# A change to a kernel

A Trainium2 kernel in raw Bass. Each change is traced through the code before it is run; then its result is given, and at the end why.

## The inputs

From the reference program:

~~~python
D_MODEL = 1024
BATCH = 1
SEQ = 256
DEPTH = 1
DEC_BATCH = 8
DEC_SEQ = 4
PAST_LEN = 2048
PAGE_SIZE = 128
D_MIX = D_MODEL
D_RET = D_MIX // 2
D_MOBA = D_MIX - D_RET
RET_HEADS = 4
RET_DK = D_RET // RET_HEADS
RET_DV = D_RET // RET_HEADS
RET_CHUNK = 128
MOBA_HEADS = 8
MOBA_HD = D_MOBA // MOBA_HEADS
MOBA_BLOCK = 256
MOBA_TOPK = 3
MOBA_Q_BLOCK = 64
N_EXPERTS = 32
TOP_K = 4
D_FF = D_MODEL
SWIGLU_LIMIT = 7.0
SWIGLU_ALPHA = 1.702
ROPE_BASE = 10000.0
EPS = 1e-5
D_IN = 4 * D_RET + 3 * D_MOBA
SPLIT_POINTS = (D_RET, 2 * D_RET, 3 * D_RET, 4 * D_RET, 4 * D_RET + D_MOBA, 4 * D_RET + 2 * D_MOBA)
NEG = -1e30
kernel_name = 'hymba_retention_moba_moe_step'
_drawn_inputs = setup_inputs
def setup_inputs(seed: int = 0) -> dict:
    key = jax.random.key(seed)
    ks = jax.random.split(key, 18)
    f32 = jnp.float32
    n_pages = PAST_LEN // PAGE_SIZE
    n_used = DEC_BATCH * n_pages
    n_phys = n_used + n_used // 4
    def nrm(k, shape, s):
        return jax.random.normal(k, shape, f32) * s
    return {
        'x_prompt': nrm(ks[0], (BATCH, SEQ, D_MODEL), 1.0),
        'x_sample': nrm(ks[1], (DEC_BATCH, DEC_SEQ, D_MODEL), 1.0),
        'cache_k': nrm(ks[2], (DEPTH, n_phys, PAGE_SIZE, MOBA_HEADS, MOBA_HD), 1.0),
        'cache_v': nrm(ks[3], (DEPTH, n_phys, PAGE_SIZE, MOBA_HEADS, MOBA_HD), 1.0),
        'state_ret': nrm(ks[4], (DEPTH, DEC_BATCH, RET_HEADS, RET_DK, RET_DV), 0.3),
        'page_table': jax.random.permutation(ks[5], n_phys)[:n_used].reshape(DEC_BATCH, n_pages).astype(jnp.int32),
        'norm1_g': 1.0 + nrm(ks[6], (DEPTH, D_MODEL), 0.02),
        'w_in': nrm(ks[7], (DEPTH, D_MODEL, D_IN), D_MODEL ** -0.5),
        'ret_norm_g': 1.0 + nrm(ks[8], (DEPTH, D_RET), 0.02),
        'w_out': nrm(ks[9], (DEPTH, D_MIX, D_MODEL), D_MIX ** -0.5),
        'norm2_g': 1.0 + nrm(ks[10], (DEPTH, D_MODEL), 0.02),
        'router_w': nrm(ks[11], (DEPTH, D_MODEL, N_EXPERTS), D_MODEL ** -0.5),
        'router_b': nrm(ks[12], (DEPTH, N_EXPERTS), 0.01),
        'w_gate_up': nrm(ks[13], (DEPTH, N_EXPERTS, D_MODEL, 2 * D_FF), D_MODEL ** -0.5),
        'b_gate_up': nrm(ks[14], (DEPTH, N_EXPERTS, 2 * D_FF), 0.01),
        'w_down': nrm(ks[15], (DEPTH, N_EXPERTS, D_FF, D_MODEL), D_FF ** -0.5),
        'b_down': nrm(ks[16], (DEPTH, N_EXPERTS, D_MODEL), 0.01),
        'final_norm_g': 1.0 + nrm(ks[17], (D_MODEL,), 0.02),
    }
def setup_inputs(seed=0):
    import zlib
    import numpy as np
    out = dict(_drawn_inputs(seed))
    spreads = {}
    factors = {'b_gate_up': 8.0, 'b_down': 8.0, 'final_norm_g': 2.853}
    for name, (base, spread) in spreads.items():
        noise = np.random.default_rng([zlib.crc32(name.encode()), seed]).standard_normal(out[name].shape)
        drawn = base * np.exp(spread * noise) if base else spread * noise
        out[name] = __import__('jax').numpy.asarray(drawn.astype(out[name].dtype))
    for name, factor in factors.items():
        out[name] = (out[name] * factor).astype(out[name].dtype)
    return out
~~~

## The kernel

This version passes the check below. Parts that the changes do not touch are left out, as marked.

~~~python
from contextlib import ExitStack
import numpy as np
import concourse.bass as bass
from concourse import mybir
F32 = mybir.dt.float32
I32 = mybir.dt.int32
U32 = mybir.dt.uint32
ALU = mybir.AluOpType
ACT = mybir.ActivationFunctionType
AXX = mybir.AxisListType.X
P = 128
D = 1024
KC = D // P
LP = 256
NS = 32
SEQS = 8
PAGES = 16
TILES = 3
TOK = LP + NS
COLS = (P, P, NS)
E = 32
F2 = 2048
SLOTS = 64
PAIRS = E // 2
ROUNDS = -(-TOK // SLOTS)
EXTRA = 18
RING = 8
WSLOT = 4096
PLACE = (0, 6, 7, 4, 5, 3, 1, 2)
PARTS = 6
# ... lines 31 to 33 left out
RH = 4
# ... lines 35 to 42 left out
GAMMA = [1.0 - 2.0 ** (-5 - h) for h in range(RH)]
def shape_constants():
    parts = []
    def put(name, a):
        full = np.zeros((P, a.shape[1]), np.float32)
        full[: a.shape[0]] = a
# ... lines 49 to 55 stand in the diff
    ang = [(p.astype(np.float32)[:, None] * inv[None]).astype(np.float32) for p in pos]
# ... lines 57 to 71 left out
    qd = np.zeros((P, TILES * RH))
    kd = np.zeros((P, TILES * RH))
# ... lines 74 to 96 left out
    table, at = {"late": (first_late, 0)}, 0
    for name, a in parts:
        table[name] = (at, a.shape[1])
        at += a.shape[1]
    return table, np.ascontiguousarray(np.concatenate([a for _, a in parts], 1))
class Ring:
    def __init__(self, banks, full, empty):
        self.banks, self.full, self.empty, self.n, self.base = banks, full, empty, 0, 0
    def bank(self):
        return self.banks[self.n % 2]
    def wait_empty(self, pe):
        if self.n >= 2:
            pe.wait_ge(self.empty, self.base + (self.n - 1))
    def filled(self, instruction):
        instruction.then_inc(self.full, 1)
        self.n += 1
        return self.n
    def wait_full(self, eng):
        eng.wait_ge(self.full, self.base + (self.n + 1))
    def emptied(self, instruction):
        instruction.then_inc(self.empty, 1)
        self.n += 1
        return self.n
# ... lines 120 to 124 left out
def build_kernel(nc, t, table, outs):
    with ExitStack() as ctx:
        def sem(name):
            return ctx.enter_context(nc.semaphore(name))
# ... lines 129 to 131 left out
        arena = ctx.enter_context(nc.sbuf_tensor("arena", [P, WORDS], F32))
        psum = ctx.enter_context(nc.psum_tensor("psum", [P, 8, 512], F32))
        def at(start, *dims):
            flat = arena[:, start:start + int(np.prod(dims))]
            if len(dims) == 1:
                return flat
            names = "abcd"[:len(dims)]
            return flat.rearrange(f"p ({' '.join(names)}) -> p {' '.join(names)}",
                                  **dict(zip(names, dims)))
        gate_slot = [at(WSLOT * place, 2, F2) for place in PLACE]
        down_slot = [at(WSLOT * place, 4, D) for place in PLACE]
        win = at(0, 3, KC, 512)
        state = at(12288, SEQS, RH, P)
        DN = 16384
        kt_sb = at(DN, 2, 4 * 512)
# ... lines 147 to 159 stand in the diff
        def const(name):
            a, n = table[name]
            return consts[:, a:a + n]
        ident = const("ident")
        cur = C0 + ncols
        gain = at(cur, 28); cur += 28
        gain_in = at(cur, P); cur += P
        stat = at(cur, 64); cur += 64
# ... lines 168 to 181 stand in the diff
        s_raw = at(SR, 2, PAGES * P)
        Q = cur; cur += 3328
        mq_t = at(Q, 4, TOK)
        mk_t = at(Q + 1152, 4, TOK)
# ... lines 186 to 196 stand in the diff
        pt_own = at(DN + 7936, 2, P)
        out_s0, out_s1 = mv_s, pt_sb[:, 0, :]
        assert cur <= WORDS, cur
        tmp = at(Q, TILES, RH, P)
        sc_p = at(Q + 1536, 2, RH, P)
        st1 = at(Q + 2560, RH, P)
        sc_s = at(Q + 3072, RH, NS)
        qdm = at(HT, RH, SEQS, 36)
        qdm_flat = at(HT, RH, 288)
# ... lines 206 to 240 left out
        before = at(Q + 1114, 2, 64)
# ... lines 242 to 261 left out
        w_out = t["w_out"][0].rearrange("(k p) e -> p k e", p=P)
# ... lines 263 to 270 stand in the diff
        consts_in, tables_in, gains_in, pages_in, router_in = map(sem, (
# ... lines 272 to 280 stand in the diff
        state_in, y_in, fg_in, bias_in = map(sem, ("state_in", "y_in", "fg_in", "bias_in"))
        a_full, a_empty, d_full, d_empty = map(sem, ("a_full", "a_empty", "d_full", "d_empty"))
        act_step, dve_step, pool_step = map(sem, ("act_step", "dve_step", "pool_step"))
        zeroed = sem("zeroed")
# ... lines 285 to 288 left out
        v_used, o_norm = sem("v_used"), sem("o_norm")
        p_bias, p_exp, p_probs = map(sem, ("p_bias", "p_exp", "p_probs"))
        mvs_ready, mk_stored, mv_stored = map(sem, ("mvs_ready", "mk_stored", "mv_stored"))
        rot_done, kdec_ready, qdec_ready, vblk_ready = map(sem, (
            "rot_done", "kdec_ready", "qdec_ready", "vblk_ready"))
# ... lines 294 to 309 left out
        lin_ready, selg_eq, qdm_zero = sem("lin_ready"), sem("selg_eq"), sem("qdm_zero")
# ... lines 311 to 314 left out
        mark = {}
        block = ctx.enter_context(nc.Block())
        def wait_all(engine, marks):
            for semaphore, value in marks:
                engine.wait_ge(semaphore, value)
# ... lines 320 to 338 stand in the diff
            A = Ring((0, 1), a_full, a_empty)
            V = Ring((2, 3), d_full, d_empty)
            mm, tr = nc.tensor.matmul, nc.tensor.transpose
            def transposes(ring, blocks, rows=P):
                ring.wait_empty(pe)
                b = ring.bank()
                col = 0
                for src in blocks:
                    m = src.shape[1]
# ... lines 348 to 387 stand in the diff
            V.wait_empty(pe)
# ... lines 389 to 400 left out
            def sample_part(b):
                pe.wait_ge(win_in[b % 3], 16 * (b // 3 + 1))
                w = win[:, b % 3]
                A.wait_empty(pe)
                for k in range(KC):
                    for j in range(4):
                        last = mm(psum[NS * j:NS * (j + 1), A.bank(), 0:P],
                                  h_t[:, k, LP:TOK], w[:, k, j * P:(j + 1) * P],
                                  start=k == 0, stop=k == KC - 1)
                return A.filled(last)
# ... lines 411 to 478 left out
            mark["z4"] = [(a_empty, n_rk)]
# ... lines 480 to 486 stand in the diff
                pe.wait_ge(own_probs, g + 1)
                V.wait_empty(pe)
                tr(psum[0:NS, V.bank(), 0:P], own_s[:, g, :], ident)
                pe.wait_ge(o_recip, g + 1)
                for s in range(4):
                    last = mm(psum[NS * s:NS * (s + 1), V.bank(), P:P + 1], ident[:, s::4], sm[:, g, 50:51],
                              start=True, stop=True)
                return V.filled(last)
            def values(v, n_pt, n_own=None):
                g, q = v // 4, v % 4
                pe.wait_ge(a_empty, n_pt)
                if q == 0:
                    pe.wait_ge(s_evac, 8)
                    pe.wait_ge(d_empty, n_own)
                    pe.wait_ge(mvs_ready, 1)
# ... lines 502 to 519 stand in the diff
                V.wait_empty(pe)
                heads = HEADS0[4 * u:4 * u + 4] if u < 2 else HEADS1[2 * (u - 2):2 * (u - 2) + 2]
                for n, h in enumerate(heads):
                    r = 64 * (h % 2)
                    tile, w = (0, P) if u < 2 else (1, LP)
                    last = mm(psum[:, V.bank(), n * w:(n + 1) * w],
# ... lines 526 to 535 stand in the diff
            mark["prompt_t"] = [(A.full, A.n), (V.full, V.n)]
            pe.wait_ge(a_empty, A.n)
            pe.wait_ge(d_empty, V.n)
            pe.wait_ge(a_empty, mv)
            for half, ring in ((0, A), (1, V)):
# ... lines 541 to 553 left out
# ... lines 554 to 566 stand in the diff
                for tile, ring in ((0, A), (1, V), (2, sample_ring)):
                    r = COLS[tile]
                    rt.append((ring, transposes(ring, [src[0:r, tile, c, :] for c in range(4)], r)))
            pe.wait_ge(qdec_ready, 1)
# ... lines 571 to 578 stand in the diff
                w = COLS[tile]
                lo = tile * P
                V.wait_empty(pe)
                for h in range(RH):
                    last = mm(psum[0:w, V.bank(), h * w:(h + 1) * w], rk_t[:, h, lo:lo + w],
# ... lines 584 to 590 stand in the diff
                    last = mm(psum[:, ring.bank(), h * P:(h + 1) * P], k_dec[:, tile, h, :],
                              z_rv[:, tile, h * P:(h + 1) * P], start=True, stop=True)
                n = ring.filled(last)
# ... lines 594 to 599 stand in the diff
                              win[:, (7 + half) % 3, k, :], start=k == 4, stop=k == 3,
                              skip_group_check=True)
# ... lines 602 to 852 left out
        def _(act):
            A = Ring((0, 1), a_full, a_empty)
            chain = [0]
            def link(ins):
                chain[0] += 1
                ins.then_inc(act_step, 1)
                act.wait_ge(act_step, chain[0])
            def copy(out, in_, scale=1.0):
                return nc.scalar.activation(out, in_, ACT.Copy, scale=scale)
            def evacuate(out, rows=P, width=512):
                A.wait_full(act)
                A.emptied(copy(out, psum[0:rows, A.bank(), 0:width]))
            def evacuate_sample(out):
                A.wait_full(act)
                for j in range(4):
                    ins = copy(out[:, P * j:P * (j + 1)], psum[NS * j:NS * (j + 1), A.bank(), 0:P])
                A.emptied(ins)
# ... lines 870 to 903 left out
            def evacuate_block(dst, tile=0):
                A.wait_full(act)
                A.emptied(copy(dst[:, tile, :], psum[:, A.bank(), :], scale=stat[:, 6 + tile:7 + tile]))
# ... lines 907 to 910 left out
            def probabilities(g):
# ... lines 912 to 916 left out
                ins.then_inc(probs_ready, 1)
                nc.scalar.activation(own_s[:, g, :], own_s[:, g, :], ACT.Exp,
                                     bias=sm[:, g, 32:33], scale=SCALE,
# ... lines 920 to 926 stand in the diff
            evacuate_block(z[:, 0])
# ... lines 928 to 952 left out
            act.wait_ge(a_empty, A.n)
            copy(mv_s[0:NS, :], z[0:NS, 2, 2, :]).then_inc(mvs_ready, 1)
            evacuate_block(z[:, 0])
            evacuate_scores(4)
# ... lines 957 to 971 stand in the diff
                                           bias=pm[:, 16 + b:17 + b], scale=SCALE,
                                           accum_out=pm[:, 32 + b:33 + b])
            for h in range(MH):
                s = s_prompt[:, 8 + 2 * h:10 + 2 * h, :]
# ... lines 976 to 999 stand in the diff
            evacuate_pt(6)
# ... lines 1001 to 1007 stand in the diff
                                 bias=const("eps")).then_inc(std_ready, 1)
# ... lines 1009 to 1077 left out
        def _(dve):
# ... lines 1079 to 1081 left out
            def link(ins):
                chain[0] += 1
                ins.then_inc(dve_step, 1)
                dve.wait_ge(dve_step, chain[0])
            def evacuate(out, rows=P, width=512):
                V.wait_full(dve)
                V.emptied(v.tensor_copy(out, psum[0:rows, V.bank(), 0:width]))
            def evacuate_sample(out):
                V.wait_full(dve)
                for j in range(4):
                    ins = v.tensor_copy(out[:, P * j:P * (j + 1)], psum[NS * j:NS * (j + 1), V.bank(), 0:P])
                V.emptied(ins)
# ... lines 1094 to 1100 left out
            def evacuate_t(dst, tile):
                w = COLS[tile]
                V.wait_full(dve)
# ... lines 1104 to 1112 stand in the diff
            evacuate_scaled(h_t, P, 0, range(4, 8), gain)
            evacuate_scaled(h_t, P, 1, range(4, 8), gain)
            dve.wait_ge(x_rms, 2)
# ... lines 1116 to 1125 stand in the diff
                    if u >= 2:
                        dve.wait_ge(k_scored, u - 1)
                    v.transpose(kt_sb[:, u % 2, :].rearrange("p (e b r) -> p r e b", e=16, b=32),
                                k_raw[:, u % 4, :]).then_inc(k_trans, 1)
            k_transposes(0, 1)
            q_full, q_n, q_bank = mark["q_sample"]
            dve.wait_ge(q_full, q_n)
# ... lines 1133 to 1138 stand in the diff
                    for u in range(2):
                        dst = qk[32 * s:32 * (s + 1), :, 4 * c + 2 * u:4 * c + 2 * u + 2,
# ... lines 1141 to 1143 left out
            def choose(g):
# ... lines 1145 to 1162 left out
                link(v.reduce_max(w[:, 33:34], w[:, 34:36], axis=AXX))
# ... lines 1164 to 1170 stand in the diff
                ps = psum[:, V.bank(), :].rearrange("p (c s h i) -> p c s h i", c=4, s=4, h=MH)
                for c in range(4):
                    for u in range(2):
                        dst = mix_t[64 * u:64 * (u + 1), 4 + c, LP + 16 * g:LP + 16 * (g + 1)]
                        ins = v.tensor_copy(dst.rearrange("p (s i) -> p s i", s=4),
                                            ps[64 * u:64 * (u + 1), c, :, 2 * c + u, :])
                V.emptied(ins)
            def evacuate_own(g):
                dve.wait_ge(own_probs, g + 1)
                w = sm[:, g, :]
                link(v.reduce_sum(w[:, 49:50], w[:, 40:49], axis=AXX))
                v.reciprocal(w[:, 50:51], w[:, 49:50]).then_inc(o_recip, 1)
                V.wait_full(dve)
                v.tensor_copy(w[:, 51:52], psum[:, V.bank(), P:P + 1])
                V.emptied(v.tensor_copy(pt_own[0:NS, g, :], psum[0:NS, V.bank(), 0:P]))
            k_transposes(1, 20)
            dve.wait_ge(own_full, 1)
# ... lines 1188 to 1196 stand in the diff
                V.wait_full(dve)
                if u < 2:
                    ins = v.tensor_tensor(s_prompt[:, 4 * u:4 * u + 4, :],
# ... lines 1200 to 1210 left out
# ... lines 1211 to 1219 stand in the diff
                            pm[:, 48:56].unsqueeze(2).broadcast_to([P, 8, P]), ALU.mult)
# ... lines 1221 to 1236 stand in the diff
            dve.wait_ge(qdm_zero, 1)
# ... lines 1238 to 1249 left out
            dve.wait_ge(*mark["st1"])
            for h in range(RH):
                ins = v.scalar_tensor_tensor(st2[:, h, :], st1[:, h, :], GAMMA[h] ** P,
# ... lines 1253 to 1258 stand in the diff
                    s = state[:, 4 * half:4 * half + 4, h, :]
# ... lines 1260 to 1272 left out
            link(v.reduce_sum(stat[:, 24:36], tm, axis=AXX))
# ... lines 1274 to 1280 stand in the diff
            dve.wait_ge(std_ready, 1)
# ... lines 1282 to 1492 left out
        def _(pool):
            g_ = nc.gpsimd
            chain = [0]
            def link(ins):
                chain[0] += 1
                ins.then_inc(pool_step, 1)
                pool.wait_ge(pool_step, chain[0])
# ... lines 1500 to 1505 left out
            pool.wait_ge(k_rows_ready, 1)
            for u in range(K_UNITS):
                if u >= 4:
                    pool.wait_ge(k_trans, u - 3)
# ... lines 1510 to 1552 stand in the diff
            pool.dma_start(outs[7][0].rearrange("s h k v -> k (s h) v"),
                           state.rearrange("p s h v -> p (s h) v")).then_inc(state_stored, 16)
# ... lines 1555 to 1564 left out
            link(g_.memset(gates.rearrange("p a b -> p (a b)"), 0.0))
            pool.sem_inc(moe_zero, 1)
        @block.sync
        def _(sp):
            head = table["lane"][0] + 1
            sp.dma_start(consts[:, 0:head], t["shape_consts"][:, 0:head]).then_inc(consts_in, 16)
            sp.dma_start(x_sb[0:NS, 2, :], x_s).then_inc(x_in[2], 16)
            sp.dma_start(x_sb[:, 0, :], x_p[:, 0, :]).then_inc(x_in[0], 16)
            sp.dma_start(gain_in[0:8, :], t["norm1_g"][0].rearrange("(k p) -> k p", p=P)).then_inc(gains_in, 16)
# ... lines 1574 to 1582 stand in the diff
                    sp.wait_ge(*mark[f"block{b - 3}"])
                src = w_in[:, :, 512 * BLOCKS[b]:512 * (BLOCKS[b] + 1)] if b < 7 else \
                    w_out[:, :, 512 * (b - 7):512 * (b - 6)]
                sp.dma_start(win[:, b % 3], src).then_inc(win_in[b % 3], 16)
            def store(prompt, sampled, slot, done):
                sp.dma_start(prompt[0, 0].rearrange("(t p) h d -> p t (h d)", p=P),
                             z[:, slot, 0:2, :]).then_inc(done, 16)
                sp.dma_start(sampled[0].rearrange("s i h d -> (s i) (h d)"),
                             z[0:NS, slot, 2, :]).then_inc(done, 16)
# ... lines 1592 to 1598 stand in the diff
# ... lines 1599 to 1601 left out
# ... lines 1602 to 1623 stand in the diff
                    src, dst = src[256 * part:256 * (part + 1), :], gate_slot[slot]
                else:
                    src = w_dn[e] if isinstance(e, int) else w_dn[bass.ds(e, 1)].rearrange("a d f -> (a d) f")
                    src, dst = src[512 * (part - 4):512 * (part - 3), :], down_slot[slot]
                sp.dma_start(dst, src.rearrange("(p m) n -> p m n", p=P)).then_inc(wt_in[slot], 16)
            def load_turn(t):
# ... lines 1630 to 1636 stand in the diff
            sp.wait_ge(*mark["pt7"])
            sp.wait_ge(y_zero, 1)
# ... lines 1639 to 1645 stand in the diff
# ... lines 1646 to 1708 left out
~~~

## The check

Each version is built for the chip and then run in the instruction-level simulator with its race detector on. The run must end, and the outputs must be finite and agree with the reference within bounds. A version can fail by a data race, a semaphore race, a deadlock, NaN or inf, wrong values, a read of memory that it has not written, or a refusal by the build. The simulator fills memory that was never written with NaN and refuses most reads of bytes that still belong to an earlier tile.

## Change 1, to the kernel above

~~~diff
--- before.py
+++ after.py
@@ -49,7 +49,7 @@
         parts.append((name, full))
     put("ident", np.eye(P))
     put("eps", np.full((P, 1), EPS))
-    put("lane", (np.arange(P) % 32)[:, None])
+    put("lane", np.stack([np.arange(P) % 32, np.arange(P) % 64], 1))
     half = 64
     inv = (np.float32(10000.0) ** (-np.arange(half, dtype=np.float32) / half)).astype(np.float32)
     pos = [np.arange(P), P + np.arange(P), PAGES * P + np.arange(NS) % 4]
@@ -147,13 +147,12 @@
         x_sb = at(DN + 4096, TILES, D)
         pt_prompt = at(DN, 24, P)
         s_prompt = at(12288, 24, P)
-        rot_q = at(DN, TILES, RH, P)
-        rot_k = at(DN + 1536, TILES, RH, P)
-        rq_t = at(DN + 3072, RH, TOK)
-        rk_t = at(DN + 4224, RH, TOK)
+        rq_t = at(DN, RH, TOK)
+        rk_t = at(DN + 1152, RH, TOK)
+        z_rg = at(DN + 3072, TILES, 512)
+        turn_2 = at(DN + 4608, TILES, RH, 64)
         z_rv = at(DN + 5376, TILES, 512)
         q_dec = at(DN + 6912, 2, RH, P)
-        ret_o, sig_g = rot_q, rot_k
         KV = DN + 8192
         C0 = KV + 8192
         consts = at(C0, ncols)
@@ -168,14 +167,17 @@
         own_s = at(cur, 2, NS); cur += 2 * NS
         sm = at(cur, 2, 64); cur += 128
         pm = at(cur, 64); cur += 64
-        page_sb = at(cur, SEQS * PAGES)[0:1].bitcast(I32); cur += SEQS * PAGES
+        page_all = at(cur, SEQS * PAGES).bitcast(I32); cur += SEQS * PAGES
         cmp = at(cur, 2, 8, 8); cur += 128
-        kv = at(KV, 4, 4, 512)
+        v_raw = at(KV, 2, 4, 2 * 512)
         k_raw = at(KV, 4, 4 * 512)
         HT = cur; cur += 2304
         h_t = at(HT, KC, TOK)
         Z = cur; cur += 4608
         z = at(Z, 3, TILES, 512)
+        rot_q = at(Z, TILES, RH, P)
+        rot_k = at(Z + TILES * 512, TILES, RH, P)
+        ret_o, sig_g = rot_q, rot_k
         k_dec = at(Z + 2 * TILES * 512, TILES, RH, P)
         mv_s = at(cur, 512); cur += 512
         SR = cur; cur += 4096
@@ -186,11 +188,12 @@
         qk = at(Q + 2304, 2, 16, NS)
         MX = cur; cur += 2304
         mix_t = at(MX, KC, TOK)
-        gain2_in = at(MX + D + 512, 256)
+        gain2_in = at(SR + 256, 256)
         q_own = at(MX + D, 2, 4, NS)
-        pages_b = at(MX + D + 256, 2, PAGES).bitcast(I32)
-        k_rows = at(MX + D + 288, 2 * PAGES).bitcast(U32)
-        q_t32 = at(MX + D + 320, P)
+        k_rows = at(MX + D + 256, 2 * PAGES).bitcast(U32)
+        v_rows = at(MX + D + 288, SEQS, PAGES // 2).bitcast(U32)
+        turn_1 = at(MX, TILES, RH, 64)
+        q_t32 = at(SR, P)
         o_sb = (at(SR + 1024, 512), mv_s)
         PT = cur; cur += 1024
         pt_sb = at(PT, 2, 512)
@@ -263,8 +266,8 @@
         w_gu = t["w_gate_up"][0]
         w_dn = t["w_down"][0]
         ck = t["cache_k"][0].rearrange("n (b r) h d -> (n b) (r h d)", r=4)
-        cv = t["cache_v"][0].rearrange("n p h d -> n p (h d)")
-        n_phys = cv.shape[0]
+        cv = t["cache_v"][0].rearrange("n (b r) h d -> (n b) (r h d)", r=2)
+        n_phys = cv.shape[0] // 64
         BLOCKS = [4, 5, 6, 0, 1, 2, 3]
         SLOT = [0, 1, 2, 0, 1, 2, 0]
         late_in, st2_stored = sem("late_in"), sem("st2_stored")
@@ -272,9 +275,9 @@
             "consts_in", "tables_in", "gains_in", "pages_in", "router_in"))
         x_in = [sem(f"x_in{i}") for i in range(TILES)]
         win_in = [sem(f"win_in{i}") for i in range(3)]
-        v_in = [sem(f"v_in{i}") for i in range(4)]
+        v_in = [sem(f"v_in{i}") for i in range(2)]
         k_in = [sem(f"k_in{i}") for i in range(4)]
-        v_pages_in = sem("v_pages_in")
+        v_rows_ready = sem("v_rows_ready")
         k_rows_ready, k_trans, k_scored = map(sem, ("k_rows_ready", "k_trans", "k_scored"))
         qt_ready, qk_zero, qk_ready, q_own_ready, o_recip = map(sem, (
             "qt_ready", "qk_zero", "qk_ready", "q_own_ready", "o_recip"))
@@ -320,19 +323,9 @@
         def extra_pairs(engine):
             engine.wait_ge(over_ready, 1)
             return engine.value_load(n_over_i[0:1, 0:1], min_val=0, max_val=EXTRA)
-        def load_pages(engine, seqs, done, cache, g, i, wait):
-            pages = {}
-            for s in seqs:
-                row = page_sb[0:1, bass.ds(i * 4 + PAGES * (4 * g + s), 4)]
-                pages[s] = nc.values_load_multi_w_load_instructions(
-                    row, engines=[engine.engine], min_val=0, max_val=n_phys - 1)[1]
-            for j in range(4):
-                wait(j)
-                for s in seqs:
-                    engine.dma_start(kv[:, j, s, :], cache[bass.ds(pages[s][j], 1)].rearrange("a p n -> p (a n)"))\
-                        .then_inc(done[j], 16)
         K_UNITS = 2 * PAGES
-        UNITS_IN = (3, 3, 3, 3, 3, 4, 3, 3, 4, 3)
+        V_SETS = PAGES
+        UNITS_IN = (3, 3, 3, 3, 3, 4, 3, 3, 4, 3, 0, 0, 0, 0)
         assert sum(UNITS_IN) == K_UNITS
         @block.tensor
         def _(pe):
@@ -348,40 +341,9 @@
                     last = tr(psum[0:m, b, col:col + rows], src, ident[0:rows, 0:rows])
                     col += rows
                 return ring.filled(last)
-            def project(b, after_first=lambda: None):
-                w = win[:, b % 3]
-                pe.wait_ge(win_in[b % 3], 16 * (b // 3 + 1))
-                lhs = h_t
-                marks = []
-                for tile, ring in ((0, A), (1, V)):
-                    ring.wait_empty(pe)
-                    for k in range(KC):
-                        last = mm(psum[:, ring.bank(), :], lhs[:, k, tile * P:(tile + 1) * P],
-                                  w[:, k, :], start=k == 0, stop=k == KC - 1)
-                    marks.append((ring, ring.filled(last)))
-                    if tile == 0:
-                        after_first()
-                ring = V if b % 2 else A
-                ring.wait_empty(pe)
-                for k in range(KC):
-                    for j in range(4):
-                        last = mm(psum[NS * j:NS * (j + 1), ring.bank(), 0:P],
-                                  lhs[:, k, LP:TOK], w[:, k, j * P:(j + 1) * P],
-                                  start=k == 0, stop=k == KC - 1)
-                marks.append((ring, ring.filled(last)))
-                mark[f"block{b}"] = (ring.full, ring.n)
-                mark[f"z{b}"] = [(r.empty, n) for r, n in marks]
-                return marks
             def evacuated(marks):
                 for ring, n in marks:
                     pe.wait_ge(ring.empty, n)
-            def z_transposes(slot, sample_ring, before=()):
-                got = []
-                for tile, ring in ((0, A), (1, V), (2, sample_ring)):
-                    r = COLS[tile]
-                    n = transposes(ring, [z[0:r, slot, tile, c * P:(c + 1) * P] for c in range(4)], r)
-                    got.append((ring, n))
-                return got
             pe.sem_inc(u_read, 1)
             pe.wait_ge(consts_in, 16)
             pe.wait_ge(gains_in, 64)
@@ -480,7 +442,8 @@
             def p_transposes(v):
                 g, q = v // 4, v % 4
                 pe.wait_ge(probs_ready, g + 1)
-                n = transposes(A, [s_raw[:, g, (4 * q + j) * P:(4 * q + j + 1) * P] for j in range(4)])
+                n = transposes(A, [s_raw[:, g, 512 * q + 256 * x + r:512 * q + 256 * (x + 1):2]
+                                   for x in range(2) for r in range(2)])
                 mark[f"pt{v}"] = (a_full, n)
                 return n
             def own_transposes(g):
@@ -502,18 +465,25 @@
                     for s in range(4):
                         mm(psum[NS * s:NS * (s + 1), 6 + g, :], pt_own[0:NS, g, s::4],
                            mv_s[0:NS, :], start=True, stop=False, skip_group_check=True)
-                for j in range(4):
-                    pe.wait_ge(v_in[j], 64 * (v + 1))
-                    for s in range(4):
-                        last = mm(psum[NS * s:NS * (s + 1), 6 + g, :],
-                                  pt_sb[:, v % 2, j * P + s:(j + 1) * P:4],
-                                  kv[:, j, s, :], start=False, stop=q == 3 and j == 3,
-                                  skip_group_check=True)
+                for x in range(2):
+                    pe.wait_ge(v_in[x], 64 * (v + 1))
+                    for r in range(2):
+                        for s in range(4):
+                            j = 2 * x + r
+                            last = mm(psum[NS * s:NS * (s + 1), 6 + g, :],
+                                      pt_sb[:, v % 2, j * P + s:(j + 1) * P:4],
+                                      v_raw[:, x, s, 512 * r:512 * (r + 1)], start=False,
+                                      stop=q == 3 and j == 3, skip_group_check=True)
                     last.then_inc(v_used, 1)
             def o_transposes(g):
                 pe.wait_ge(o_norm, g + 1)
                 n = transposes(V, [o_sb[g][:, c * P:(c + 1) * P] for c in range(4)])
                 mark[f"o_t{g}"] = (d_full, n)
+            prompt_part(5, 0)
+            prompt_part(5, 1)
+            n_rv = sample_part(5)
+            mark["block5"] = (a_full, A.n)
+            mark["z5"] = [(a_empty, n_rv)]
             pt = p_transposes(0)
             po = own_transposes(0)
             for u in range(6):
@@ -526,10 +496,16 @@
                               mq_t[r:r + 64, h // 2, tile * P:(tile + 1) * P],
                               mk_t[r:r + 64, h // 2, 0:w], start=True, stop=True)
                 V.filled(last)
-            rv = project(5, lambda: values(0, pt, po))
+            values(0, pt, po)
+            prompt_part(6, 0)
             pt = p_transposes(1)
             values(1, pt)
+            prompt_part(6, 1)
+            n_rg = sample_part(6)
+            mark["block6"] = (a_full, A.n)
+            mark["z6"] = [(a_empty, n_rg)]
             pt = p_transposes(2)
+            values(2, pt)
             pe.wait_ge(p_probs, 1)
             for u in range(6):
                 n = transposes(V if u % 2 else A, [s_prompt[:, 4 * u + j, :] for j in range(4)])
@@ -554,13 +530,6 @@
                 ring.filled(last)
             mark["prompt_o"] = [(A.full, A.n), (V.full, V.n)]
             prompt_mix = [(A, A.n), (V, V.n)]
-            values(2, pt)
-            pt = p_transposes(3)
-            values(3, pt)
-            pt = p_transposes(4)
-            po = own_transposes(1)
-            project(6, lambda: values(4, pt, po))
-            o_transposes(0)
             pe.wait_ge(rot_done, 2)
             rt = []
             for src, sample_ring in ((rot_q, A), (rot_k, V)):
@@ -571,8 +540,8 @@
             rt.append((A, transposes(A, [q_dec[:, 0, c, :] for c in range(4)])))
             rt.append((V, transposes(V, [q_dec[0:NS, 1, c, :] for c in range(4)], NS)))
             mark["ret_t"] = [(A.full, A.n), (V.full, V.n)]
-            pt = p_transposes(5)
-            values(5, pt)
+            pt = p_transposes(3)
+            values(3, pt)
             evacuated(rt)
             sc = []
             for tile in range(3):
@@ -584,7 +553,7 @@
                               rq_t[:, h, lo:lo + w], start=True, stop=True)
                 sc.append(V.filled(last))
             pe.wait_ge(kdec_ready, 1)
-            evacuated(rv)
+            pe.wait_ge(a_empty, n_rv)
             for tile, ring in ((0, A), (1, V)):
                 ring.wait_empty(pe)
                 for h in range(RH):
@@ -594,6 +563,12 @@
                 if tile == 0:
                     n_st1 = n
                     mark["st1"] = (a_empty, n)
+            pt = p_transposes(4)
+            po = own_transposes(1)
+            values(4, pt, po)
+            o_transposes(0)
+            pt = p_transposes(5)
+            values(5, pt)
             def output_part(tile, half, bank, chunks):
                 for k in chunks:
                     last = mm(psum[:, bank, :], mix_t[:, k, tile * P:(tile + 1) * P],
@@ -920,7 +895,7 @@
                                      accum_out=sm[:, g, 48:49]).then_inc(own_probs, 1)
             def evacuate_pt(v):
                 if v >= 2:
-                    act.wait_ge(v_used, 4 * (v - 1))
+                    act.wait_ge(v_used, 2 * (v - 1))
                 evacuate(pt_sb[:, v % 2, :])
             act.wait_ge(qt_ready, 1)
             evacuate_sample(z[0:NS, 0, 2, :])
@@ -957,15 +932,17 @@
             evacuate_block(z[:, 0], 1)
             evacuate_scores(5)
             evacuate_sample(z[0:NS, 0, 2, :])
-            probabilities(0)
             act.wait_ge(mk_stored, 32)
             evacuate_block(z[:, 1])
             evacuate_scores(6)
             evacuate_block(z[:, 1], 1)
             evacuate_scores(7)
             evacuate_sample(z[0:NS, 1, 2, :])
+            evacuate_block(z_rv)
+            probabilities(0)
+            evacuate_block(z_rv, 1)
+            evacuate_sample(z_rv[0:NS, 2, :])
             evacuate_pt(0)
-            evacuate_block(z_rv)
             act.wait_ge(p_bias, 1)
             for b in range(MH):
                 ins = nc.scalar.activation(s_prompt[:, b, :], s_prompt[:, b, :], ACT.Exp,
@@ -976,24 +953,24 @@
                 ins = nc.scalar.activation(s, s, ACT.Exp, bias=pm[:, 24 + h:25 + h], scale=SCALE,
                                            accum_out=pm[:, 40 + h:41 + h])
             ins.then_inc(p_exp, 1)
+            evacuate_block(z_rg)
             evacuate_pt(1)
+            evacuate_block(z_rg, 1)
+            evacuate_sample(z_rg[0:NS, 2, :])
             evacuate_pt(2)
             for u in range(0, 6, 2):
                 evacuate(pt_prompt[:, 4 * u:4 * u + 4, :].rearrange("p b t -> p (b t)"))
             A.wait_full(act)
             A.emptied(copy(mix_t[:, 4:6, 0:LP], psum[:, A.bank(), :].rearrange("p (c w) -> p c w", c=2)))
-            probabilities(1)
-            evacuate_pt(3)
-            evacuate_pt(4)
-            act.wait_ge(rot_done, 1)
-            evacuate_block(z[:, 0])
-            evacuate_sample(z[0:NS, 0, 2, :])
             evacuate_t(rq_t, 0)
             evacuate_t(rq_t, 2)
             evacuate_t(rk_t, 0)
             evacuate(qd_t.rearrange("p h t -> p (h t)"))
+            probabilities(1)
+            evacuate_pt(3)
+            evacuate(st1.rearrange("p h t -> p (h t)"))
+            evacuate_pt(4)
             evacuate_pt(5)
-            evacuate(st1.rearrange("p h t -> p (h t)"))
             act.wait_ge(qdec_ready, 1)
             act.wait_ge(kdec_ready, 1)
             evacuate_sample(ret_o[0:NS, 2].rearrange("p h d -> p (h d)"))
@@ -1001,7 +978,7 @@
             evacuate(ret_o[:, 0].rearrange("p h d -> p (h d)"))
             evacuate(ret_o[:, 1].rearrange("p h d -> p (h d)"))
             wait_all(act, mark["z6"])
-            nc.scalar.activation(sig_g, z[:, 0].rearrange("p t (h d) -> p t h d", h=RH),
+            nc.scalar.activation(sig_g, z_rg.rearrange("p t (h d) -> p t h d", h=RH),
                                  ACT.Sigmoid).then_inc(sig_ready, 1)
             act.wait_ge(var_ready, 1)
             nc.scalar.activation(stat[:, 36:48], stat[:, 24:36], ACT.Sqrt, scale=1.0 / P,
@@ -1104,9 +1081,13 @@
                 V.emptied(v.tensor_copy(dst[:, 0:4, tile * P:tile * P + w],
                                         psum[:, V.bank(), 0:4 * w].rearrange("p (c w) -> p c w", c=4)))
             evacuate(gain, width=28)
-            dve.wait_ge(pages_in, 64)
-            v.tensor_scalar(k_rows, pages_b.rearrange("p g n -> p (g n)"), 32.0, const("lane"),
-                            ALU.mult, ALU.add).then_inc(k_rows_ready, 1)
+            dve.wait_ge(pages_in, 16)
+            for s in range(4):
+                part = slice(32 * s, 32 * (s + 1))
+                ins = v.tensor_scalar(k_rows[part].rearrange("p (g n) -> p g n", g=2),
+                                      page_all[part].rearrange("p (g s n) -> p s g n", g=2, s=4)[:, s],
+                                      32.0, const("lane")[part, 0:1], ALU.mult, ALU.add)
+            ins.then_inc(k_rows_ready, 1)
             dve.wait_ge(x_rms, 1)
             v.reciprocal(stat[:, 8:9], stat[:, 5:6]).then_inc(x_rstd, 1)
             dve.wait_ge(d_empty, 1)
@@ -1116,10 +1097,6 @@
             v.reciprocal(stat[:, 6:8], stat[:, 3:5]).then_inc(x_rstd, 1)
             dve.wait_ge(x_rstd, 2)
             dve.wait_ge(zeroed, 2)
-            def evacuate_block(dst):
-                V.wait_full(dve)
-                V.emptied(v.tensor_scalar(dst[:, 1, :], psum[:, V.bank(), :], stat[:, 7:8], None,
-                                          ALU.mult))
             def k_transposes(first, last):
                 for u in range(first, last):
                     dve.wait_ge(k_in[u % 4], 16 * (u // 4 + 1))
@@ -1133,6 +1110,11 @@
             v.transpose(q_t32, psum[:, q_bank, 0:P]).then_inc(qt_ready, 1)
             dve.wait_ge(qt_ready, 1)
             dve.wait_ge(qk_zero, 1)
+            for j in range(2):
+                part = slice(64 * j, 64 * (j + 1))
+                ins = v.tensor_scalar(v_rows[part], page_all[part].rearrange("p (s m two) -> p s m two", s=SEQS, two=2)
+                                      [:, :, :, j], 64.0, const("lane")[part, 1:2], ALU.mult, ALU.add)
+            ins.then_inc(v_rows_ready, 1)
             for s in range(4):
                 for c in range(4):
                     src = q_t32[32 * c:32 * (c + 1), :].rearrange("p (u w g s i) -> p s u g w i", u=2, w=2, g=2, s=4)
@@ -1164,7 +1146,7 @@
                 link(v.tensor_scalar(w[:, 32:33], w[:, 33:34], -SCALE, None, ALU.mult))
                 v.tensor_scalar(bias, bias, w[:, 32:33], None, ALU.add).then_inc(soft_bias, 1)
             def normalise(g):
-                dve.wait_ge(v_used, 16 * (g + 1))
+                dve.wait_ge(v_used, 8 * (g + 1))
                 v.tensor_scalar(o_sb[g], psum[:, 6 + g, :], sm[:, g, 51:52], None, ALU.mult).then_inc(o_norm, 1)
             def heads_to_mix(g):
                 V.wait_full(dve)
@@ -1188,9 +1170,23 @@
             dve.wait_ge(tables_in, 16)
             v.tensor_tensor(own_s.rearrange("p g t -> p (g t)"), psum[:, 5, 0:2 * NS],
                             const("own_mask"), ALU.add).then_inc(own_ready, 1)
+            k_transposes(20, K_UNITS)
             dve.wait_ge(own_ready, 1)
             choose(0)
-            k_transposes(20, K_UNITS)
+            cos, sin = (const(n).rearrange("p (t f) -> p t f", t=TILES).unsqueeze(2)
+                        .broadcast_to([P, TILES, RH, 64]) for n in ("cos", "sin"))
+            def rotate(w, waits):
+                for semaphore, value in waits:
+                    dve.wait_ge(semaphore, value)
+                x1, x2 = w[:, :, :, 0:64], w[:, :, :, 64:128]
+                v.tensor_tensor(turn_1, x1, sin, ALU.mult)
+                link(v.tensor_tensor(turn_2, x2, sin, ALU.mult))
+                v.tensor_tensor(x1, x1, cos, ALU.mult)
+                link(v.tensor_tensor(x2, x2, cos, ALU.mult))
+                v.tensor_tensor(x1, x1, turn_2, ALU.subtract)
+                link(v.tensor_tensor(x2, x2, turn_1, ALU.add))
+                dve.sem_inc(rot_done, 1)
+            rotate(rot_q, mark["z3"])
             evacuate_own(0)
             causal = const("causal")
             for u in range(6):
@@ -1211,9 +1207,11 @@
             v.reduce_max(pm[:, 0:8], s_prompt[:, 0:8, :], axis=AXX)
             link(v.reduce_max(pm[:, 8:16], s_prompt[:, 8:24, :].rearrange("p (h b) t -> p h (b t)", h=8), axis=AXX))
             v.tensor_scalar(pm[:, 16:32], pm[:, 0:16], -SCALE, None, ALU.mult).then_inc(p_bias, 1)
-            choose(1)
-            evacuate_block(z_rv)
-            evacuate_sample(z_rv[0:NS, 2, :])
+            rotate(rot_k, mark["z4"])
+            qd = const("q_dec").rearrange("p (t h) -> p t h", t=TILES)
+            kd = const("k_dec").rearrange("p (t h) -> p t h", t=TILES)
+            v.tensor_tensor(q_dec, rot_q[:, 1:3], qd[:, 1:3].unsqueeze(3).broadcast_to([P, 2, RH, P]),
+                            ALU.mult).then_inc(qdec_ready, 1)
             dve.wait_ge(p_exp, 1)
             link(v.reciprocal(pm[:, 48:64], pm[:, 32:48]))
             v.tensor_tensor(s_prompt[:, 0:8, :], s_prompt[:, 0:8, :],
@@ -1221,16 +1219,18 @@
             s1 = s_prompt[:, 8:24, :].rearrange("p (h b) t -> p h (b t)", h=8)
             v.tensor_tensor(s1, s1, pm[:, 56:64].unsqueeze(2).broadcast_to([P, 8, LP]), ALU.mult)\
                 .then_inc(p_probs, 1)
+            choose(1)
             for u in range(1, 6, 2):
                 evacuate(pt_prompt[:, 4 * u:4 * u + 4, :].rearrange("p b t -> p (b t)"))
             V.wait_full(dve)
             V.emptied(v.tensor_copy(mix_t[:, 6:8, 0:LP],
                                     psum[:, V.bank(), :].rearrange("p (c w) -> p c w", c=2)))
-            evacuate_own(1)
-            dve.wait_ge(rot_done, 1)
-            evacuate_block(z[:, 0])
-            normalise(0)
-            heads_to_mix(0)
+            for semaphore, value in mark["prompt_o"]:
+                dve.wait_ge(semaphore, value)
+            dve.wait_ge(mv_stored, 32)
+            dve.wait_ge(mvs_ready, 1)
+            v.tensor_tensor(k_dec, rot_k, kd.unsqueeze(3).broadcast_to([P, TILES, RH, P]),
+                            ALU.mult).then_inc(kdec_ready, 1)
             evacuate_t(rq_t, 1)
             evacuate_t(rk_t, 1)
             evacuate_t(rk_t, 2)
@@ -1253,6 +1253,9 @@
                                              psum[:, V.bank(), h * P:(h + 1) * P], ALU.mult, ALU.add)
             dve.wait_ge(d_empty, V.emptied(ins))
             dve.sem_inc(st2_ready, 1)
+            evacuate_own(1)
+            normalise(0)
+            heads_to_mix(0)
             def new_states(h):
                 for half in range(2):
                     V.wait_full(dve)
@@ -1274,7 +1277,7 @@
             dve.sem_inc(var_ready, 1)
             new_states(2)
             dve.wait_ge(sig_ready, 1)
-            zg = z[:, 0].rearrange("p t (h d) -> p (t h) d", h=RH)
+            zg = z_rg.rearrange("p t (h d) -> p (t h) d", h=RH)
             sg = sig_g.rearrange("p t h d -> p (t h) d")
             link(v.tensor_tensor(sg, sg, zg, ALU.mult))
             link(v.tensor_tensor(ro, ro, sg, ALU.mult))
@@ -1510,43 +1513,42 @@
                 pool.indirect_dma_start(out=k_raw[:, u % 4, :], out_offset=None, in_=ck,
                                         in_offset=bass.IndirectOffsetOnAxis(ap=k_rows[:, u:u + 1], axis=0),
                                         bounds_check=n_phys * 32 - 1).then_inc(k_in[u % 4], 16)
-            cos, sin = (const(n).rearrange("p (t f) -> p t f", t=TILES).unsqueeze(2)
-                        .broadcast_to([P, TILES, RH, 64]) for n in ("cos", "sin"))
-            pool.wait_ge(tables_in, 16)
-            wait_all(pool, mark["prompt_o"])
-            t1, t2 = tmp[:, :, :, 0:64], tmp[:, :, :, 64:128]
-            for slot, dst, waits in ((0, rot_q, mark["z3"]), (1, rot_k, mark["z4"])):
-                wait_all(pool, waits)
-                src = z[:, slot].rearrange("p t (h d) -> p t h d", h=RH)
-                x1, x2 = src[:, :, :, 0:64], src[:, :, :, 64:128]
-                o1, o2 = dst[:, :, :, 0:64], dst[:, :, :, 64:128]
-                g_.tensor_tensor(t1, x2, sin, ALU.mult)
-                g_.tensor_tensor(o1, x1, cos, ALU.mult)
-                g_.tensor_tensor(t2, x1, sin, ALU.mult)
-                link(g_.tensor_tensor(o2, x2, cos, ALU.mult))
-                g_.tensor_tensor(o1, o1, t1, ALU.subtract)
-                link(g_.tensor_tensor(o2, o2, t2, ALU.add))
-                pool.sem_inc(rot_done, 1)
-            qd = const("q_dec").rearrange("p (t h) -> p t h", t=TILES)
-            kd = const("k_dec").rearrange("p (t h) -> p t h", t=TILES)
-            g_.tensor_tensor(q_dec, rot_q[:, 1:3], qd[:, 1:3].unsqueeze(3).broadcast_to([P, 2, RH, P]),
-                             ALU.mult).then_inc(qdec_ready, 1)
-            pool.wait_ge(mv_stored, 32)
-            pool.wait_ge(mvs_ready, 1)
-            g_.tensor_tensor(k_dec, rot_k, kd.unsqueeze(3).broadcast_to([P, TILES, RH, P]),
-                             ALU.mult).then_inc(kdec_ready, 1)
-            pool.wait_ge(*mark["block6"])
-            link(g_.memset(qdm_flat.rearrange("p a b -> p (a b)"), 0.0))
-            pool.sem_inc(qdm_zero, 1)
-            pool.wait_ge(*mark["pt3"])
-            wait_all(pool, mark["z5"])
-            for h in range(RH):
+            def v_set(n):
+                if n < 2:
+                    pool.wait_ge(k_trans, K_UNITS - 2 + 2 * n)
+                else:
+                    pool.wait_ge(v_used, n - 1)
+                for s in range(4):
+                    row = v_rows[:, 4 * (n // 8) + s, n % 8:n % 8 + 1]
+                    pool.indirect_dma_start(out=v_raw[:, n % 2, s, :], out_offset=None, in_=cv,
+                                            in_offset=bass.IndirectOffsetOnAxis(ap=row, axis=0),
+                                            bounds_check=n_phys * 64 - 1).then_inc(v_in[n % 2], 16)
+            def v_block(h):
                 if h:
                     pool.wait_ge(*mark[f"vblk{h - 1}"])
                 g_.tensor_tensor(v_blk[0:NS],
                                  z_rv[0:NS, 2, h * P:(h + 1) * P].unsqueeze(1).broadcast_to([NS, SEQS, P]),
                                  const("seq_mask")[0:NS].unsqueeze(2).broadcast_to([NS, SEQS, P]),
                                  ALU.mult).then_inc(vblk_ready, 1)
+            pool.wait_ge(v_rows_ready, 1)
+            for n in range(8):
+                v_set(n)
+            pool.wait_ge(*mark["block6"])
+            link(g_.memset(qdm_flat.rearrange("p a b -> p (a b)"), 0.0))
+            pool.sem_inc(qdm_zero, 1)
+            for n in range(8, 12):
+                v_set(n)
+            pool.wait_ge(tables_in, 16)
+            pool.wait_ge(*mark["pt3"])
+            wait_all(pool, mark["z5"])
+            v_block(0)
+            v_set(12)
+            v_set(13)
+            v_block(1)
+            v_set(14)
+            v_set(15)
+            v_block(2)
+            v_block(3)
             pool.wait_ge(st2_ready, 1)
             pool.dma_start(outs[4][0, 0].rearrange("h k v -> k h v"), st2).then_inc(st2_stored, 16)
             pool.wait_ge(state_new, 1)
@@ -1574,9 +1576,7 @@
             sp.dma_start(gain_in[8:16, :], t["norm2_g"][0].rearrange("(k p) -> k p", p=P)).then_inc(gains_in, 16)
             sp.dma_start(gain_in[16:20, :], t["ret_norm_g"][0].rearrange("(k p) -> k p", p=P)).then_inc(gains_in, 16)
             sp.dma_start(gain2_in[0:4, :], t["norm2_g"][0].rearrange("(k c) -> k c", k=4)).then_inc(gains_in, 16)
-            rows = t["page_table"].rearrange("(g s) n -> s g n", s=4)
-            for s in range(4):
-                sp.dma_start(pages_b[32 * s:32 * (s + 1)], rows[s].partition_broadcast(32)).then_inc(pages_in, 16)
+            sp.dma_start(page_all, t["page_table"].rearrange("s n -> (s n)").partition_broadcast(P)).then_inc(pages_in, 16)
             sp.dma_start(x_sb[:, 1, :], x_p[:, 1, :]).then_inc(x_in[1], 16)
             def load_block(b):
                 if b >= 3:
@@ -1592,7 +1592,6 @@
             load_block(0)
             load_block(1)
             sp.dma_start(consts[:, head:], t["shape_consts"][:, head:ncols]).then_inc(tables_in, 16)
-            sp.dma_start(page_sb[:, :], t["page_table"].rearrange("(a s) n -> a (s n)", a=1)).then_inc(v_pages_in, 16)
             load_block(2)
             load_block(3)
             wait_all(sp, mark["z1"])
@@ -1602,22 +1601,11 @@
             wait_all(sp, mark["z2"])
             store(outs[3], outs[6], 2, mv_stored)
             load_block(6)
-            sp.wait_ge(v_pages_in, 16)
-            for v in range(8):
-                def wait(j, v=v):
-                    if v == 0:
-                        sp.wait_ge(k_trans, K_UNITS - 3 + j)
-                    else:
-                        sp.wait_ge(v_used, 4 * (v - 1) + j + 1)
-                load_pages(sp, range(4), v_in, cv, v // 4, v % 4, wait)
-                if v == 0:
-                    load_block(7)
-                if v == 2:
-                    load_block(8)
-                if v == 3:
-                    wait_all(sp, mark["prompt_t"])
-                    sp.dma_start(state.rearrange("p s h v -> p (s h) v"),
-                                 t["state_ret"][0].rearrange("s h k v -> k (s h) v")).then_inc(state_in, 16)
+            load_block(7)
+            load_block(8)
+            wait_all(sp, mark["prompt_t"])
+            sp.dma_start(state.rearrange("p s h v -> p (s h) v"),
+                         t["state_ret"][0].rearrange("s h k v -> k (s h) v")).then_inc(state_in, 16)
             def load_part(e, part, slot):
                 if part < 4:
                     src = w_gu[e] if isinstance(e, int) else w_gu[bass.ds(e, 1)].rearrange("a d f -> (a d) f")
@@ -1630,7 +1618,7 @@
                 load_part(t // PARTS, t % PARTS, t % RING)
             sp.wait_ge(*mark["block6"])
             load_turn(0)
-            sp.wait_ge(rot_done, 2)
+            sp.wait_ge(kdec_ready, 1)
             sp.dma_start(rw, t["router_w"][0].rearrange("(k p) e -> p k e", p=P)).then_inc(router_in, 16)
             sp.dma_start(rb, t["router_b"][0:1].partition_broadcast(P).rearrange("p a e -> p (a e)"))\
                 .then_inc(router_in, 16)
@@ -1639,7 +1627,7 @@
             sp.dma_start(y[:, 0:2, :], x_p).then_inc(y_in, 16)
             sp.dma_start(y[0:NS, 2, :], x_s).then_inc(y_in, 16)
             sp.dma_start(f_gain, t["final_norm_g"].partition_broadcast(P)).then_inc(fg_in, 16)
-            sp.wait_ge(v_used, 32)
+            sp.wait_ge(v_used, V_SETS)
             load_turn(1)
             load_turn(2)
             sp.wait_ge(st2_ready, 1)
~~~

### Trace

1. The diff, hunk by hunk.
- `lane` becomes two columns (mod 32, mod 64).
- `rq_t`, `rk_t`, `z_rg` and `turn_2` are placed from `DN`. `rot_q`/`rot_k` become in-place views of `z` slots 0 and 1.
- `page_all` replaces `page_sb`. `v_raw` replaces `kv` as two sets of 4 x 1024 words.
- `gain2_in` and `q_t32` move to `SR`. `k_rows` is at MX+1280, `v_rows` at MX+1312, `turn_1` at MX.
- `cv` becomes rows of two tokens. `v_in` has two semaphores, and `v_rows_ready` replaces `v_pages_in`.
- `load_pages` and `project` go. PE gets `prompt_part`/`sample_part` for blocks 5 and 6, and the `values` order changes.
- `p_transposes` uses stride-2 columns. `v_used` now counts 2 per `values` call.
- ACT evacuates all of z_rv and z_rg. DVE does the rotation, `q_dec` and `k_dec`. Pool does the V gathers. SP drops the V loads.

2. Slot reuse of `v_raw`. Set 0 covers KV..KV+4096, which is `k_raw` slots 0 and 1, last used by units 28 and 29. `pool.wait_ge(k_trans, K_UNITS - 2 + 2 * n)` gives 30 for set 0 and 32 for set 1, so both close. For set n >= 2 the slot was used by set n-2, whose increment brings `v_used` to n-1, and `pool.wait_ge(v_used, n - 1)` matches: set 2 waits 1, set 9 waits 8, set 15 waits 14.

3. Counts. `values(v)` waits `v_in[x]` at 64*(v+1). Set 2v+x adds 4 x 16, giving 64 at v=0, 256 at v=3 and 512 at v=7. DMAs sharing a semaphore across sets are separated by `v_used`, so a later set cannot fill an earlier count. `evacuate_pt(v)` waits 2(v-1): v=2 waits 2, which is `values(0)` complete. `normalise` waits 8 and 16. All agree.

4. Row indices. For partition 64j+l, `v_rows` holds 64*page(2m+j)+l, two tokens each, in range of `n_phys * 64 - 1`. The gather is [128, 1024] from rows of 1024 words. Shapes agree, and the start partitions 0 and 64 are shared by the input and the scalar.

5. In-place rotation. `turn_1` and `turn_2` are written and linked before x1 and x2 change, and each later read is behind a `link`. `rotate(rot_q, mark["z3"])` and `rotate(rot_k, mark["z4"])` wait for the evacuations. Slot 1 is refilled only after `act.wait_ge(mk_stored, 32)`. `k_dec` in slot 2 waits for `mv_stored` and `mvs_ready`. No fault here.

6. New `DN` places. `z_rg` (DN+3072..4608) lies on `kt_sb`, but block 6 follows all scored units on PE. `rq_t`/`rk_t` lie on `pt_prompt`; ACT and DVE write them only after transposes issued on PE behind the prompt output matmuls, and the Trainium skill states that matmuls complete in program order. Closed.

7. Does `v_rows` keep its bytes for as long as Pool reads it? It is `at(MX + D + 288, SEQS, PAGES // 2)`: words MX+1312 to MX+1376, on all partitions. `mix_t = at(MX, KC, TOK)` spans MX to MX+2304 with rows of 288. Chunk 4 begins at MX+1152, so `v_rows` occupies columns 160 to 223 of chunk 4. ACT writes `copy(mix_t[:, 4:6, 0:LP], ...)`, whose chunk-4 part is MX+1152..MX+1408, covering every word of `v_rows`. `k_rows`, at MX+1280..1312, is also covered, but its last gather is complete before the scores.

8. When does that ACT write run against the gathers? PE order is `values(0)`, `values(1)`, `values(2)`, the prompt transposes, the prompt output matmuls, the rot transposes, then `values(3)`. ACT's copy waits for the A-ring prompt output. What it inherits through `A.wait_full(act)` is everything PE had waited on: `v_in` counts for v = 0, 1, 2, so sets 0 to 5 have landed and their index reads are ordered before it.

9. Sets 6 and 7 belong to v=3. Set 6 waits `v_used` 5 and set 7 waits `v_used` 6, both met inside `values(2)`. After that Pool is free to issue, and the index reads of `v_rows[:, s, 6]` and `v_rows[:, s, 7]` proceed. PE first waits for those landings in `values(3)`, after it has filled the prompt output. ACT waits on nothing else from Pool between `evacuate_pt(2)` and the mix copy: the two even-bank evacuations and `A.wait_full(act)` carry no Pool progress past set 5. DVE's `p_probs`, on which PE waits, is ordered by `p_exp` and gives no `v_set` information either. So nothing orders the index reads of sets 6 and 7 with the ACT write over the same words.

10. Sets 8 to 15 for completeness. Set 8 waits `v_used` 7, incremented in `values(3)`. That call waits `a_empty` for pt 3, which ACT raises after the mix copy on its own in-order queue. So set 8 reads `v_rows[:, 4 + s, 0]` after attention outputs have replaced the indices. Float bit patterns read as U32 are mostly far above `n_phys * 64 - 1`. This is ordered, so it is no race, but the gather for group 1 is certainly ruined: either a bounds refusal or stale V data. Could Pool have issued everything earlier? No: `v_set(15)` needs `v_used` 14.

11. Deadlock, briefly. Pool waits `block6` after set 7, and PE reaches block 6 before `values(2)`. DVE's `qdm_zero` wait is met by the memset before set 8. `v_block(0)` follows set 11, which needs `v_used` 10, from `values(4)`; the PE work before that needs no `v_blk` in the printed lines. No cycle is seen. The hidden lines on the vblk matmuls are not judged.

12. `gain2_in` and `q_t32` in `SR`: both are consumed before the first scores, which need `qk_ready`, are evacuated to `s_raw`. Closed.

13. Weighing. The defect is the life of `v_rows` inside `mix_t` chunk 4. Its first meeting is the ACT mix copy against Pool's index reads for sets 6 and 7, which no semaphore orders on any schedule. The corrupted indices of sets 8 to 15 come later in time and would give an out-of-bounds access or wrong values if the race were not reported. The forecast is a data race at the prompt mix copy, with the out-of-bounds gather ranked second.

Verdict before the run: it fails with a data race (chance of passing: 4 in 100).

### Result

The version failed with a data race.

~~~text
RaceCondition: Single-core race (core 0)
READ(arena) without proper synchronization with prior op WRITE(arena) that updates tables_in to 16, but this READ only waited on tables_in >= 0. The prior op is SDMA packets on HWDGE queue of SP (qSPDynamicHW) engines 0,1,2,3,4,5,6,7,8,9,10,11,12,13,14,15 (#11 on engine 0).
Prior Instruction I-4473 :  SP DMACopy out=[dt.float32@arena_set+32898:[[53176, 128], [1, 1316]]] in=[dt.float32@shape_consts_set+130:[[2054, 128], [1, 1316]]] queue=qSPDynamicHW mode=Copy oob_is_err=True cce_op=AluOpType.bypass single_packet=False ant_dge_precooked=True  update:S[tables_in]+=16
Current Instruction I-3255 : DVE TensorScalarPtr wait:S[qk_zero]>=1 out=[dt.uint32@arena_set+51106:[[53176, 64], [1, 64]]] in=[dt.int32@arena_set+34690:[[53176, 64], [2, 64]], 64, dt.float32@arena_set+32898:[[53176, 64], [1, 1]]] op0=AluOpType.mult reverse0=False op1=AluOpType.add reverse1=False apply_transpose=False is_tensor_scalar_addr=False is_scalar_tensor_tensor=False is_tensor_tensor_scan=False negate_second_output=False 
~~~

## Trying a fix

The message sets two accesses of `arena` word 32898 against each other. The write is SP's second constants DMA, I-4473, which starts at `shape_consts` column 130, moves 1316 columns and raises `tables_in` to 16. The read is DVE's I-3255, a `v_rows` computation, which takes one column at 32898 as its scalar and has only `tables_in >= 0`. `ident` fills columns 0 to 127, `eps` 128 and `lane` now 129 and 130. `head = table["lane"][0] + 1` is still 130, so the mod-64 column that the change added to `put("lane", ...)` falls into the late transfer. The repair must bring both columns with `consts_in`; widening `head` does so for both DMAs. Apart from this message, steps 7 to 10 show `v_rows` lying in chunk 4 of `mix_t` while gathers still need it. It needs another home as well.

~~~diff
--- before.py
+++ after.py
@@ -192,5 +192,5 @@
         q_own = at(MX + D, 2, 4, NS)
         k_rows = at(MX + D + 256, 2 * PAGES).bitcast(U32)
-        v_rows = at(MX + D + 288, SEQS, PAGES // 2).bitcast(U32)
+        v_rows = gain_in[:, 0:SEQS * PAGES // 2].bitcast(U32).rearrange("p (s m) -> p s m", s=SEQS)
         turn_1 = at(MX, TILES, RH, 64)
         q_t32 = at(SR, P)
@@ -1569,5 +1569,5 @@
         @block.sync
         def _(sp):
-            head = table["lane"][0] + 1
+            head = table["lane"][0] + 2
             sp.dma_start(consts[:, 0:head], t["shape_consts"][:, 0:head]).then_inc(consts_in, 16)
             sp.dma_start(x_sb[0:NS, 2, :], x_s).then_inc(x_in[2], 16)
~~~

Column 130 now arrives beside column 129, under the semaphore that already covers the `k_rows` read. `v_rows` takes 64 of the 128 words of `gain_in`, whose transposed contents DVE has evacuated into `gain` before it writes the indices, so no space is added. The attention outputs no longer reach the indices. The risks are a left-out later use of `gain_in`, and a further ordering fault in the moved retention or gather work that the early stop hid. Chance of passing: 72 in 100.

The patched version passed the check.

The patched version passed, but was not run on a chip. The run bears out the widened `head`, which cures the reported race and gives up no part of the change. It does not test the `v_rows` hunk alone, so that hunk is not proven. The try's "must bring both columns with `consts_in`" is too strict: a DVE wait for `tables_in` to reach 16 before the `v_rows` instructions would order the read as well. The forecast's statement that `gain_in` is transposed and then evacuated into `gain` rests on left-out lines and is only likely, as is that nothing later uses `gain_in`.

## Why change 1 failed

The deciding rule is in the Trainium skill's DMA page: only a DMA's full semaphore count shows that its data has landed. DVE's own `dve.wait_ge(tables_in, 16)` comes later, after `k_transposes(1, 20)`. Before the change `lane` was one column, inside the first DMA; PE waits for `consts_in`, and DVE's `evacuate(gain, width=28)` follows PE's fill. A chip could therefore form V row numbers from an unloaded column; not run.

The trace in hindsight. The forecast was right, but by a wrong cause: the trace blamed the life of `v_rows`, while the run stopped at the split of the constants.

Step 4, "`v_rows` holds 64*page(2m+j)+l", is false on some orders: the column giving l may not be loaded. Step 13, "The defect is the life of `v_rows` inside `mix_t` chunk 4", is false of the reported fault, which is met first. Step 6, "lies on `kt_sb`", holds for 1024 of the 1536 words of `z_rg`; the other 512 lie on `x_sb`. Step 9, "the two even-bank evacuations", is a miscount: `for u in range(0, 6, 2)` makes three, none of which carries Pool progress past set 5.

The overlap of steps 7 to 10 recounts correctly: words 1312 to 1376 of `mix_t`, under ACT's 1152 to 1408. No run tested it alone. The patched version lacks it, since `v_rows` lies on `gain_in`. Step 12's use of `gain2_in` rests on left-out lines.

To carry over. When a constant table entry grows a column and the table is loaded by several DMAs split at a computed column, recompute the split and check which semaphore covers each column before its first read.
